# A change to a kernel

A Trainium2 kernel in raw Bass. Each change is traced through the code before it is run; then its result is given, and at the end why.

## The inputs

From the reference program:

~~~python
D_MODEL = 1024
BATCH = 1
SEQ = 256
DEPTH = 1
CHUNK = 64
EPS = 1e-6
LRU_WIDTH = D_MODEL
LRU_HEADS = 8
LRU_HEAD_DIM = LRU_WIDTH // LRU_HEADS
LRU_CONV = 4
LRU_C = 8.0
CONV_WIDTH = D_MODEL
CONV_GROUPS = 8
CONV_K = 3
N_BRANCHES = 2
IN_COLS = 2 * LRU_WIDTH + 3 * CONV_WIDTH + N_BRANCHES * D_MODEL
PEER_HEADS = 8
PEER_NKEYS = 128
PEER_N = PEER_NKEYS * PEER_NKEYS
PEER_DKEY = 256
PEER_HALF = PEER_DKEY // 2
PEER_TOPK = 16
PEER_BLOCK = 128
DEPTH_2 = 2
N_MIXERS = 4
ROPE_THETA = 500000.0
Q_BLOCK = 128
LN_EPS = 1e-5
RMS_EPS = 1e-6
MAX_POS_OFFSET = 4096
DIFF_HEADS = 8
DIFF_HEAD_DIM = 64
FOX_HEADS = 16
FOX_HEAD_DIM = 64
MLA_HEADS = 16
MLA_NOPE = 64
MLA_ROPE = 32
MLA_V = 64
MLA_Q_RANK = 384
MLA_KV_RANK = 256
MOBA_HEADS = 16
MOBA_HEAD_DIM = 64
MOBA_BLOCK = 256
MOBA_TOPK = 3
MOBA_Q_CHUNK = 32
PARTIAL_ROT = 64 // 4
D_FF = 2816
CONV_WIDTH_2 = 3
DEEPNORM_ALPHA = (2 * DEPTH_2) ** 0.25
DEEPNORM_BETA = (8 * DEPTH_2) ** -0.25
_drawn_inputs = setup_inputs
def setup_inputs(seed=0):
    out = dict(first_inputs(seed))
    for name, value in second_inputs(seed + 1).items():
        if name != "x":
            out[name + "_2"] = value
    return out
def setup_inputs(seed=0):
    import zlib
    import numpy as np
    out = dict(_drawn_inputs(seed))
    spreads = {}
    factors = {'b_a': 37.703,
     'b_x': 25.341,
     'diff_lambda_q2_2': 8.0,
     'diff_lambda_k2_2': 8.0,
     'diff_subln_g_2': 86.277,
     'ffn_conv_b_2': 8.0,
     'diff_lambda_q1_2': 64.0,
     'diff_lambda_k1_2': 8.0}
    for name, (base, spread) in spreads.items():
        noise = np.random.default_rng([zlib.crc32(name.encode()), seed]).standard_normal(out[name].shape)
        drawn = base * np.exp(spread * noise) if base else spread * noise
        out[name] = __import__('jax').numpy.asarray(drawn.astype(out[name].dtype))
    for name, factor in factors.items():
        out[name] = (out[name] * factor).astype(out[name].dtype)
    return out
~~~

## The kernel

This version passes the check below. Parts that the changes do not touch are left out, as marked.

~~~python
import math
from contextlib import ExitStack
import numpy as np
import concourse.bass as bass
from concourse import mybir
F32 = mybir.dt.float32
F32R = mybir.dt.float32r
I32 = mybir.dt.int32
U32 = mybir.dt.uint32
ALU = mybir.AluOpType
ACT = mybir.ActivationFunctionType
AX = mybir.AxisListType
SEQ, D = 256, 1024
PARTS = 128
TB = SEQ // PARTS
KC = D // PARTS
HALF = 512
EPS_RMS, EPS_LN = 1e-6, 1e-5
MIX_GROUPS = 7
HEADS, NKEYS, TOPK = 8, 128, 16
D_FF = 2816
FF_CHUNKS = D_FF // PARTS
ALPHA = 4 ** 0.25
LAMBDA_INIT = 0.8 - 0.6 * math.exp(0.0)
SCALE = 64 ** -0.5
MASKED = -1e30
GELU_C, GELU_A = math.sqrt(2.0 / math.pi), 0.044715
TWO_PI_PARTS = (6.28125, 0.0019350051879882812, 3.019916050561733e-07)
ROUND = 1.5 * 2.0 ** 23
G1, CA, CAB, BA, BX, LAM, CB, G2, SP4, NSP4, HBA, HBX = 0, 1, 5, 6, 7, 8, 9, 12, 13, 14, 15, 16
NP = 17
IDENT, PERM, IOTA, FREQ, HSEL = 0, 128, 256, 384, 385
NCONST = 401
EARLY_OF_ROUND = (3, 4, 4, 9)
EARLY = sum(EARLY_OF_ROUND)
LATE = NKEYS - EARLY
ARENA = 32768
class Chain:
    def __init__(self, eng, sem):
        self.eng, self.sem, self.base, self.n = eng, sem, 0, 0
        self.it, self.per = None, 0
    def enter(self, it, per, rounds_before=0):
        self.it, self.per = it, per
        self.start, self.first = self.base + self.n, rounds_before
        self.base, self.n = self.start, 0
    def leave(self, rounds):
        assert self.n == self.per, (self.n, self.per)
        self.base, self.n, self.it = self.start + rounds * self.per, 0, None
    def step(self, ins):
        ins.then_inc(self.sem, 1)
        self.n += 1
        return ins
    def wait(self):
        if self.it is None:
            self.eng.wait_ge(self.sem, self.base + self.n)
        else:
            self.eng.wait_ge(self.sem, (self.it - self.first) * self.per + (self.base + self.n))
    def link(self, ins):
        self.step(ins)
        self.wait()
STREAM = [("mix", 8 * KC), ("mix_out", KC), ("query", 16), ("expert", NKEYS + LATE),
          ("diff_v", KC), ("diff_qk", 16), ("diff_out", KC), ("ffn0", 3 * FF_CHUNKS),
          ("fox_f", 1), ("fox_v", KC), ("fox_qk", 16), ("fox_out", KC), ("ffn1", 3 * FF_CHUNKS)]
TOTAL = sum(n for _, n in STREAM)
RING = 4
def start_of(phase):
    count = 0
    for name, n in STREAM:
        if name == phase:
            return count
        count += n
    raise KeyError(phase)
class Piece:
    def __init__(self, phase, k, it=0, per=0):
        assert per % RING == 0 or isinstance(it, int)
        self.n = (start_of(phase) if phase else 0) + k
        self.it, self.per = it, per
        if isinstance(it, int):
            self.n, self.it, self.per = self.n + it * per, 0, 0
    @property
    def slot(self):
        return self.n % RING
    @property
    def before(self):
        return self.n // RING if isinstance(self.it, int) else self.it * (self.per // RING) + self.n // RING
    @property
    def count(self):
        return self.n // RING + 1 if isinstance(self.it, int) else self.it * (self.per // RING) + (self.n // RING + 1)
    @property
    def loads(self):
        return 16 * self.count if isinstance(self.it, int) else self.it * (16 * self.per // RING) + 16 * (self.n // RING + 1)
    def later(self, k):
        p = Piece(None, 0)
        p.n, p.it, p.per = self.n + k, self.it, self.per
        return p
def piece_u(j, it=0):
    return Piece("expert", j if j < 3 else 2 * j - 2, it, 8)
def piece_v(j, it=0):
    return Piece("expert", 2 * j + 3, it, 8) if j < LATE - 3 else Piece("expert", j + LATE, it, 4)
def piece_gate(l, n, it=0):
    return Piece(f"ffn{l}", 3 * n - 1 if n else 0, it, 12)
def piece_up(l, n, it=0):
    return Piece(f"ffn{l}", 3 * n if n else 1, it, 12)
def piece_out(l, n, it=0):
    return Piece(f"ffn{l}", 3 * n + 4 if n < FF_CHUNKS - 1 else 3 * n + 2, it, 12)
def build(nc, x, w_mix, w_gate, w_out, w_query, keys, u_tab, v_tab, diff_qk, diff_v, diff_out,
# ... lines 107 to 109 left out
    with ctx:
        def sb(name, shape, dt=F32):
            return ctx.enter_context(nc.sbuf_tensor(name, shape, dt))
        def sem(name):
            return ctx.enter_context(nc.semaphore(name))
# ... lines 115 to 128 left out
        ps = ctx.enter_context(nc.psum_tensor("ps", [PARTS, 8 * HALF], F32))
        def bank(b, lo=0, n=HALF):
            return ps[:, b * HALF + lo:b * HALF + lo + n]
        def cols(t, p, lo=0, n=D):
            return t[:, p.slot * D + lo:p.slot * D + lo + n]
        def part(lo, n):
            return arena[:, lo:lo + n]
        def at(t, start, n):
            return t[:, bass.ds(start, n)]
        def chunk_of(t, k):
            return t[:, k * SEQ:(k + 1) * SEQ]
        def weights_of(token, j, j_end):
            return arena[:, :].rearrange("p (j t) -> p j t", t=SEQ)[:, j:j_end, bass.ds(token, 4)].rearrange("p j t -> p t j")
        def coefficients(j, it):
            return coef[j % 2] if j < LATE else at(arena, it * (4 * SEQ) + j * SEQ, SEQ)
        def act_tokens(g):
            return (3,) if g % 2 == 0 else (2, 3)
        def scattered(g):
            return bank(g).rearrange("p (t j) -> p t j", t=4)
        def turned_part(t, n):
            return t[:, :].rearrange("p (c t) -> p c t", c=KC)[:, 4 * (n % 2):4 * (n % 2) + 4, n // 2 * PARTS:(n // 2 + 1) * PARTS]
# ... lines 150 to 171 left out
        M_OUT = 0
# ... lines 173 to 191 left out
        best = part(7744, 64)
        sel = part(7808, 3 * SEQ)
        expsum = part(8576, 32)
        early_u = [part(9216 + D * n, D) for n in range(4)]
# ... lines 196 to 230 left out
        turned_high, xc_high, merged_high, coef_high = (
            sem(n) for n in ("turned_high", "xc_high", "merged_high", "coef_high"))
        xc_low, merged_low, coef_low = (sem(n) for n in ("xc_low", "merged_low", "coef_low"))
        dve_steps, act_steps = sem("dve_steps"), sem("act_steps")
        pool_ready = sem("pool_ready")
# ... lines 236 to 244 left out
        q_ready, score_done, sc_ready, sc_used = (sem(n) for n in ("q_ready", "score_done", "sc_ready", "sc_used"))
        shifted_ready, exp_ready, sel_ready, sel_turned, chosen_ready = (
            sem(n) for n in ("shifted_ready", "exp_ready", "sel_ready", "sel_turned", "chosen_ready"))
        one_hots_ready, act_one_hots_ready = sem("one_hots_ready"), sem("act_one_hots_ready")
        distance_ready, scat_done, w_written = sem("distance_ready"), sem("scat_done"), sem("w_written")
        gelu_ready, coef_ready = sem("gelu_ready"), sem("coef_ready")
        xf_ready, early_done, early_gelu, early_weighed = (
            sem(n) for n in ("xf_ready", "early_done", "early_gelu", "early_weighed"))
        early_loaded = [sem(f"early_loaded{n}") for n in range(4)]
        angle_ready, rope_ready, lamdot_ready, lamexp_ready = (
# ... lines 255 to 264 left out
        def rounds(eng, n, body):
            body(0)
            with eng.Fori(1, n) as it:
                body(it)
        def opening(it):
            return isinstance(it, int) and it == 0
        def following(it, e):
            return (it, 1) if e == 0 else (it + 1, 0)
        GROUP_BANKS = (4, 0, 1, 4)
        def two_left(it):
            return not (isinstance(it, int) and it == HEADS // 2 - 1)
        def all_pairs(eng, body, n=4, chain=None, steps=0):
            body(0, 0)
            body(0, 1)
            with eng.Fori(1, n - 1) as it:
                if chain:
                    chain.enter(it, steps, 1)
                body(it, 0)
                body(it, 1)
            if chain:
                chain.leave(n - 2)
            body(n - 1, 0)
            body(n - 1, 1, last=True)
        def expert_steps(eng, step):
            step(0, 0)
            with eng.Fori(0, (LATE - 4) // 4) as it:
                for j in range(1, 5):
                    step(j, it)
            step(LATE - 3, 0)
            with eng.Fori(0, EARLY // 4) as it:
                for j in range(LATE - 2, LATE + 2):
                    step(j, it)
            for j in range(NKEYS - 2, NKEYS):
                step(j, 0)
        def ffn_steps(eng, step, chain=None, steps=0):
            step(0, 0)
            with eng.Fori(0, 4) as it:
                if chain:
                    chain.enter(it, 4 * steps)
                for n in range(1, 5):
                    step(n, it)
            if chain:
                chain.leave(4)
            for n in range(17, FF_CHUNKS):
                step(n, 0)
        @block.sync
        def _(sp):
            def load(p, src, n=D):
                if not (isinstance(p.before, int) and p.before == 0):
                    sp.wait_ge(slot_low[p.slot], p.before)
                sp.dma_start(cols(raw, p, 0, n), src).then_inc(slot_loaded[p.slot], 16)
            def pick(t, i):
                return t[i] if isinstance(i, int) else t[bass.ds(i, 1)].rearrange("o p n -> (o p) n")
            def mix_round(c):
                for g in range(MIX_GROUPS):
                    if opening(c) and g == 2:
                        sp.dma_start(params[:, :], params_in).then_inc(small_loaded, 16)
                        sp.dma_start(lambdas, lambdas_in.partition_broadcast(PARTS)).then_inc(small_loaded, 16)
                        sp.dma_start(subln[:, :], subln_in.partition_broadcast(PARTS)).then_inc(small_loaded, 16)
                    load(Piece("mix", g, c, 8), pick(w_mix[g], c))
                load(Piece("mix", 7, c, 8), pick(w_gate, c), 2 * PARTS)
            sp.dma_start(h_tok[:, D:2 * D], x[:, 1, :]).then_inc(x_loaded[1], 16)
            rounds(sp, KC, mix_round)
            sp.dma_start(ffn_params[:, :], ffn_params_in).then_inc(ffn_params_loaded, 16)
            sp.dma_start(keysT, keys).then_inc(keys_loaded, 16)
            for k in range(KC):
                load(Piece("mix_out", k), w_out[k])
            p = 0
            for it, early in enumerate(EARLY_OF_ROUND):
                for q in range(4 * it, 4 * it + 4):
                    load(Piece("query", q), w_query[q])
                if it == 3:
                    for j in range(3):
                        load(piece_u(j), u_tab[j])
                if it == 0:
                    sp.wait_ge(merged_ready, KC)
                for p in range(p, p + early):
                    if p >= 4:
                        sp.wait_ge(early_done, p - 3)
                    sp.dma_start(early_u[p % 4], u_tab[LATE + p]).then_inc(early_loaded[p % 4], 16)
                p += 1
                if it == 0:
                    sp.wait_ge(h_ready, TB)
                    sp.dma_start(h_saved, h_tok[:, :]).then_inc(h_kept, 16)
            def expert_step(j, it):
                if j == NKEYS - 2:
                    sp.wait_ge(coef_low, LATE)
                    sp.wait_ge(h_kept, 16)
                    sp.dma_start(h_back, h_saved).then_inc(h_back_loaded, 16)
                    sp.dma_start(rope[:, 0:SEQ].bitcast(I32), positions_in.partition_broadcast(PARTS)).then_inc(pos_loaded, 16)
                    sp.dma_start(mask, mask_in).then_inc(mask_loaded, 16)
                load(piece_v(j, it), pick(v_tab, it * 4 + j))
                if j < LATE - 3:
                    load(piece_u(j + 3, it), pick(u_tab, it * 4 + (j + 3)))
                if opening(it) and j == 0:
                    sp.wait_ge(one_hots_ready, SEQ // 4)
                    sp.wait_ge(act_one_hots_ready, SEQ // 4)
            expert_steps(sp, expert_step)
            def attention_weights(kind, v_src, qk_src, out_src):
                if kind == "fox":
                    load(Piece("fox_f", 0), fox_f)
                for k in range(KC):
                    load(Piece(f"{kind}_v", k), v_src[k])
                with sp.Fori(0, 4) as it:
                    for n in range(4):
                        load(Piece(f"{kind}_qk", n, it, 4), pick(qk_src, it * 4 + n))
                for k in range(KC):
                    load(Piece(f"{kind}_out", k), out_src[k])
            def ffn_weights(l):
                def step(n, it):
                    if n < FF_CHUNKS - 1:
                        load(piece_gate(l, n + 1, it), pick(ffn_in[l], it * 8 + (2 * n + 2)))
                        load(piece_up(l, n + 1, it), pick(ffn_in[l], it * 8 + (2 * n + 3)))
                    load(piece_out(l, n, it), pick(ffn_out[l], it * 4 + n))
                load(piece_gate(l, 0), ffn_in[l][0])
                load(piece_up(l, 0), ffn_in[l][1])
                ffn_steps(sp, step)
            attention_weights("diff", diff_v, diff_qk, diff_out)
            ffn_weights(0)
            attention_weights("fox", fox_v, fox_qk, fox_out)
            ffn_weights(1)
            for b in range(TB):
                sp.wait_ge(normed, 6 * TB + b + 1)
                sp.dma_start(out[:, b, :], h_tok[:, b * D:(b + 1) * D]).then_inc(stored, 16)
            sp.wait_ge(stored, 16 * TB)
        @block.gpsimd
        def _(pool):
            pool.memset(stats[:, :], -0.5).then_inc(pool_ready, 1)
            def inverse_roots(first, last):
                for n in range(TB * first, TB * last):
                    b = slice(n % TB, n % TB + 1)
                    pool.wait_ge(var_ready, n + 1)
                    pool.tensor_tensor(rstd[:, b], var[:, b], halfpow[:, b], ALU.pow).then_inc(rstd_ready, 1)
            pool.wait_ge(pool_ready, 1)
            inverse_roots(0, 3)
            pool.memset(ones256, 1.0).then_inc(pool_ready, 1)
            s = att_sems[0]
            with pool.Fori(0, HEADS) as it:
                pool.wait_ge(s["ovar_ready"], it + 1)
                pool.tensor_tensor(orstd, ovar, halfpow2, ALU.pow).then_inc(s["orstd_ready"], 1)
            inverse_roots(3, 4)
            pool.memset(bias_rows, 0.0).then_inc(pool_ready, 1)
            inverse_roots(4, 7)
        @block.scalar
        def _(a):
            chain = Chain(a, act_steps)
            a.dma_start(h_tok[:, 0:D], x[:, 0, :]).then_inc(x_loaded[0], 16)
            a.dma_start(consts[:, :], consts_in).then_inc(consts_loaded, 16)
            def load_rows(first, n):
                for r in range(n):
                    a.dma_start(rows[:, r * D:(r + 1) * D], rows_in[first + r:first + r + 1, :].partition_broadcast(PARTS)
                                ).then_inc(rows_loaded, 16)
            def sum_squares(k, centred):
                for b in range(TB):
                    if k >= 1:
                        a.wait_ge(h_ready, TB * (k - 1) + b + 1)
                    else:
                        a.wait_ge(x_loaded[b], 16)
                    bias = negmean[:, b:b + 1] if centred else 0.0
                    squares_of_h = tmp if k < 2 else part(15360, TB * D)
                    a.activation(squares_of_h[:, b * D:(b + 1) * D], h_tok[:, b * D:(b + 1) * D], ACT.Square,
                                 bias=bias, accum_out=sumsq[:, b:b + 1]).then_inc(sumsq_ready, 1)
            def take_high(p, n=D):
                a.wait_ge(slot_loaded[p.slot], p.loads)
                if not (isinstance(p.before, int) and p.before == 0):
                    a.wait_ge(slot_done[p.slot], p.before)
                a.activation(cols(high, p, 0, n), cols(raw, p, 0, n), ACT.Copy).then_inc(slot_high[p.slot], 1)
            def ahead(p, n=D):
                if p.n + RING < TOTAL:
                    take_high(p.later(RING), n)
            def evacuate_turned(k, gain=None):
                for n in range(4):
                    a.wait_ge(turned, 4 * k + n + 1)
                    if gain is None:
                        ins = a.activation(turned_part(xh, n), bank(n).rearrange("p (c t) -> p c t", c=4), ACT.Copy)
                    else:
                        for i in range(4):
                            c = 4 * (n % 2) + i
                            ins = a.activation(turned_part(xh, n)[:, i], bank(n, i * PARTS, PARTS), ACT.Copy,
                                               scale=params[:, c * NP + gain:c * NP + gain + 1])
                    ins.then_inc(turned_high, 1)
# ... lines 446 to 453 left out
            a.wait_ge(lam_neg, 1)
            a.activation(part(mx + 4200, KC), part(mx + 4200, KC), ACT.Exp, scale=-1.0).then_inc(lam_exp, 1)
            a.wait_ge(lamdot_ready, 1)
            a.activation(lam2, lam2, ACT.Exp).then_inc(lamexp_ready, 1)
            def take_root(n):
                a.wait_ge(m_ready, n)
                a.activation(root, msq, ACT.Sqrt, scale=0.25).then_inc(root_ready, 1)
            def merged_high_part(c):
                a.wait_ge(merged_ready, c + 1)
                a.activation(chunk_of(xh, c), part(M_OUT + c * SEQ, SEQ), ACT.Copy).then_inc(merged_high, 1)
            def mix_round(c, last=False):
                later = not opening(c)
                piece = [Piece("mix", g, c, 8) for g in range(8)]
                for g in range(3):
                    ahead(piece[g])
                if later:
                    take_root(c)
                    a.wait_ge(cv_done, c)
                a.activation(vb_sb, bank(1, 0, SEQ), ACT.Copy).then_inc(vb_ready, 1)
                a.wait_ge(xc_ready, c + 1)
                if later:
                    a.wait_ge(slot_done[3], piece[7].later(-8).count)
                a.activation(chunk_of(yh, 0), xc, ACT.Copy).then_inc(xc_high, 1)
                ahead(piece[3], 2 * PARTS)
                ahead(piece[4])
                if later:
                    a.wait_ge(ga_used, c)
                a.activation(sq, bank(3, 0, SEQ), ACT.Square).then_inc(sq_ready, 1)
                ahead(piece[5])
                a.wait_ge(inner_ready, c + 1)
                a.activation(tg, inner, ACT.Tanh, scale=GELU_C).then_inc(tg_ready, 1)
                ahead(piece[6])
                if later:
                    a.wait_ge(tm_used, c)
                a.activation(tm, bank(4), ACT.Tanh, scale=0.5).then_inc(tm_ready, 1)
                if last:
                    for k in range(KC - 1):
                        merged_high_part(k)
                ahead(piece[7])
                a.wait_ge(pst_ready, c + 1)
                if later:
                    a.wait_ge(merged_ready, c)
                a.activation(tr, bank(5, 0, SEQ), ACT.Tanh, scale=0.5, bias=pst[:, HBA:HBA + 1])
                a.activation(ti, bank(5, SEQ, SEQ), ACT.Tanh, scale=0.5, bias=pst[:, HBX:HBX + 1]).then_inc(ri_ready, 1)
                a.wait_ge(ri_ready, c + 1)
                a.activation(tt, tr, ACT.Tanh, scale=pst[:, SP4:SP4 + 1], bias=pst[:, SP4:SP4 + 1]).then_inc(tt_ready, 1)
                a.activation(decay, tr, ACT.Exp, scale=pst[:, NSP4:NSP4 + 1],
                             bias=pst[:, NSP4:NSP4 + 1]).then_inc(decay_ready, 1)
            mix_round(0)
            with a.Fori(1, KC - 1) as it:
                mix_round(it)
            mix_round(KC - 1, last=True)
            take_root(KC)
            merged_high_part(KC - 1)
            for c in range(KC):
                ahead(Piece("mix_out", c))
            sum_squares(1, False)
            evacuate_turned(1, G2)
            early = 0
            for it in range(4):
                for q in range(4):
                    p = Piece("query", 4 * it + q)
                    a.wait_ge(slot_done[p.slot], p.count)
                    if it >= 1:
                        a.wait_ge(score_done, it)
                    a.activation(qs[:, q * SEQ:(q + 1) * SEQ], bank(4 + q, 0, SEQ), ACT.Copy).then_inc(q_ready, 1)
                    if 4 * it + q < 15:
                        ahead(p)
                a.wait_ge(score_done, it + 1)
                if it >= 2:
                    a.wait_ge(sc_used, it - 1)
                for b in range(TB):
                    ins = a.activation(sc[it % 2][:, b * HALF:(b + 1) * HALF], bank(2 * (it % 2) + b), ACT.Copy)
                ins.then_inc(sc_ready, 1)
                for early in range(early, early + EARLY_OF_ROUND[it]):
                    a.wait_ge(early_done, early + 1)
                    a.activation(part((LATE + early) * SEQ, SEQ), bank(4 + early % 4, 0, SEQ), ACT.Gelu_apprx_tanh
                                 ).then_inc(early_gelu, 1)
                early += 1
            a.wait_ge(shifted_ready, 1)
            a.activation(sel[:, 0:SEQ], sel[:, 0:SEQ], ACT.Exp).then_inc(exp_ready, 1)
            v0, u0 = piece_v(0), piece_u(0)
            take_high(v0)
            ahead(u0)
            for b in range(2):
                a.wait_ge(sel_turned, b + 1)
                n = (2 - b) * SEQ
                a.activation(chosen[:, b * HALF:b * HALF + n], bank(b, 0, n), ACT.Copy).then_inc(chosen_ready, 1)
            a.activation(minus_weight, bank(0, 0, SEQ), ACT.Copy, scale=-1.0).then_inc(chosen_ready, 1)
            a.wait_ge(chosen_ready, 3)
            def distances(token, g):
                for u in act_tokens(g):
                    ins = a.activation(distance[2 * (g % 2) + u - 2], iota, ACT.Abs, scale=-1.0,
                                       bias=at(chosen, token + (2 * SEQ + u), 1))
                ins.then_inc(distance_ready, 1)
            def act_one_hots(token, g, n):
                a.wait_ge(distance_ready, n)
                for u in act_tokens(g):
                    ins = a.activation(one_hot_w[g % 2][:, u * PARTS:(u + 1) * PARTS], distance[2 * (g % 2) + u - 2], ACT.Relu,
                                       scale=at(minus_weight, token + u, 1), bias=at(chosen, token + u, 1))
                ins.then_inc(act_one_hots_ready, 1)
            def scatter_round(it, last=False):
                for g in range(4):
                    if not (last and g >= 2):
                        distances(it * 16 + (4 * g + 8), g)
                    a.wait_ge(scat_done, it * 4 + (g + 1))
                    a.activation(weights_of(it * 16 + 4 * g, 0, LATE), scattered(g)[:, :, 0:LATE], ACT.Copy).then_inc(w_written, 1)
                    if not (last and g >= 2):
                        act_one_hots(it * 16 + (4 * g + 8), g, it * 4 + (g + 3))
            a.wait_ge(h_kept, 16)
            for g in range(2):
                distances(4 * g, g)
                act_one_hots(4 * g, g, g + 1)
            with a.Fori(0, SEQ // 16 - 1) as it:
                scatter_round(it)
            scatter_round(SEQ // 16 - 1, last=True)
            def gelu_block(j, it=0, first=False):
                p = piece_u(j, it)
                a.wait_ge(slot_done[p.slot], p.count)
                if not first:
                    a.wait_ge(coef_low, it * 4 + (j - 1))
                a.activation(coef[j % 2], bank(4 + j % 4, 0, SEQ), ACT.Gelu_apprx_tanh).then_inc(gelu_ready, 1)
            def coef_high_part(j, it=0, first=False):
                if j < LATE:
                    a.wait_ge(coef_ready, it * 4 + (j + 1))
                if not first:
                    p = piece_v(j - 2, it)
                    a.wait_ge(slot_done[p.slot], p.count)
                a.activation(chunk_of(yh, j % 2), coefficients(j, it), ACT.Copy).then_inc(coef_high, 1)
            def expert_step(j, it):
                if j + 2 < LATE:
                    gelu_block(j + 2, it)
                if j < LATE - 2:
                    ahead(piece_v(j, it))
                if j + 2 < NKEYS:
                    coef_high_part(j + 2, it)
                if j >= LATE - 2:
                    ahead(piece_v(j, it))
                if j + 3 < LATE:
                    ahead(piece_u(j + 3, it))
            a.wait_ge(scat_done, SEQ // 4)
            gelu_block(0, first=True)
            gelu_block(1, first=True)
            coef_high_part(0, first=True)
            coef_high_part(1, first=True)
            for j in (1, 2):
                ahead(piece_u(j))
            expert_steps(a, expert_step)
            load_rows(0, 1)
            a.dma_start(fbias[0:16, :], forget_bias_in).then_inc(bias_loaded, 16)
            sum_squares(2, False)
            evacuate_turned(2)
            load_rows(1, 2)
            a.wait_ge(angle_ready, 1)
            a.activation(rope, angles, ACT.Sin).then_inc(rope_ready, 1)
            def turned_group_high(k, g):
                a.wait_ge(turned, 4 * k + g + 1)
                a.activation(xh[:, g * HALF:(g + 1) * HALF], bank(GROUP_BANKS[g]), ACT.Copy).then_inc(turned_high, 1)
            def attention(kind, s, k_turn):
                if kind == "fox":
                    ahead(Piece("fox_f", 0))
                    a.wait_ge(fz_ready, 1)
                    a.activation(fz_e, fz_e, ACT.Exp, scale=-1.0).then_inc(fexp_ready, 1)
                for k in range(KC):
                    ahead(Piece(f"{kind}_v", k))
# ... lines 619 to 621 left out
                def qk_out(it, e):
                    k_piece = Piece(f"{kind}_qk", 2 * e + 1, it, 4)
                    a.wait_ge(slot_done[k_piece.slot], k_piece.count)
                    if not opening(it):
                        a.wait_ge(s["rope_done" if kind == "diff" else "scores_done"], it * 2 + (e - 1))
                    a.activation(qk[e], bank(4), ACT.Copy).then_inc(s["qk_ready"], 1)
                def exponentials(it, e):
                    a.wait_ge(s["max_ready"], it * 2 + (e + 1))
                    for m in range(4):
                        ins = a.activation(pr[:, m * SEQ:(m + 1) * SEQ], sm[:, m * SEQ:(m + 1) * SEQ], ACT.Exp,
                                           scale=SCALE, bias=nb4[:, m:m + 1], accum_out=l4[:, m:m + 1])
                    ins.then_inc(s["probs_ready"], 1)
# ... lines 634 to 677 left out
                def hidden(n, it=0, first=False):
                    ahead(piece_gate(l, n, it))
                    a.wait_ge(s["conv_ready"], it * 4 + (n + 1))
                    a.activation(act[n % 2], conv[n % 2], ACT.Silu).then_inc(s["silu_ready"], 1)
                    ahead(piece_up(l, n, it))
                    a.wait_ge(s["hid_ready"], it * 4 + (n + 1))
                    if not first:
                        p = piece_out(l, n - 2, it)
                        a.wait_ge(slot_done[p.slot], p.count)
                    a.activation(chunk_of(yh, n % 2), hid[n % 2], ACT.Copy).then_inc(s["hid_high"], 1)
                def step(n, it):
                    if n + 1 < FF_CHUNKS:
                        hidden(n + 1, it, first=(opening(it) and n == 0))
                    ahead(piece_out(l, n, it))
# ... lines 692 to 701 left out
            attention("fox", att_sems[1], 6)
            sum_squares(5, True)
            evacuate_turned(7)
            load_rows(7, 2)
            ffn(1)
            sum_squares(6, True)
        @block.tensor
        def _(pe):
            def turn(k, src, norm=None):
                for n in range(4):
                    t = n // 2
                    if norm is not None:
                        pe.wait_ge(normed, TB * norm + t + 1)
                    for i in range(4):
                        c = 4 * (n % 2) + i
                        ins = pe.transpose(bank(n, i * PARTS, PARTS), src[:, t * D + c * PARTS:t * D + (c + 1) * PARTS], ident)
                    ins.then_inc(turned, 1)
            def products(dst, left, right, start, stop):
                pe.matmul(dst, left[1], right[0], start=start, stop=False)
                pe.matmul(dst, left[0], right[1], start=False, stop=False)
                return pe.matmul(dst, left[0], right[0], start=False, stop=stop)
            def project_in(p, dst):
                pe.wait_ge(slot_low[p.slot], p.count)
                for k in range(KC):
                    ins = products(dst, (cols(high, p, k * PARTS, PARTS), cols(low, p, k * PARTS, PARTS)),
                                   (chunk_of(xh, k), chunk_of(xl, k)), k == 0, k == KC - 1)
                ins.then_inc(slot_done[p.slot], 1)
            def project_out(p, src_high, src_low, k, first, last, norm_next=False):
                pe.wait_ge(slot_low[p.slot], p.count)
                for t in range(TB):
                    xs = slice(k * SEQ + t * PARTS, k * SEQ + (t + 1) * PARTS)
                    for half in range(2):
                        pe.matmul(bank(2 * t + half), src_low[:, xs], cols(high, p, half * HALF, HALF), start=first, stop=False)
                    for half in range(2):
                        pe.matmul(bank(2 * t + half), src_high[:, xs], cols(low, p, half * HALF, HALF), start=False, stop=False)
                    for half in range(2):
                        ins = pe.matmul(bank(2 * t + half), src_high[:, xs], cols(high, p, half * HALF, HALF), start=False, stop=last)
                    if norm_next and last and t == 0:
                        ins.then_inc(first_tile_done, 1)
                ins.then_inc(slot_done[p.slot], 1)
            pe.wait_ge(consts_loaded, 16)
            turn(0, tmp, 0)
            pe.wait_ge(xT_ready, 4)
            def mix_round(c):
                later = not isinstance(c, int)
                dsts = [(bank(0, 0, SEQ), xc_ready), (bank(1, 0, SEQ), cv_done), (bank(1, SEQ, SEQ), None),
                        (bank(2, 0, SEQ), bb_used), (bank(3, 0, SEQ), ga_used), (bank(4, 0, SEQ), tm_ready),
                        (bank(4, SEQ, SEQ), None)]
                for g, (dst, free) in enumerate(dsts):
                    if later and free is not None:
                        pe.wait_ge(free, c)
                    project_in(Piece("mix", g, c, 8), dst)
                gate = Piece("mix", 7, c, 8)
                pe.wait_ge(xc_low, c + 1)
                pe.wait_ge(slot_low[gate.slot], gate.count)
                if later:
                    pe.wait_ge(ri_ready, c)
                for n in range(2):
                    ins = products(bank(5, n * SEQ, SEQ), (cols(high, gate, n * PARTS, PARTS), cols(low, gate, n * PARTS, PARTS)),
                                   (chunk_of(yh, 0), chunk_of(yl, 0)), True, True)
                ins.then_inc(slot_done[gate.slot], 1)
            rounds(pe, KC, mix_round)
            for k in range(KC):
                pe.wait_ge(merged_low, k + 1)
                project_out(Piece("mix_out", k), xh, xl, k, k == 0, k == KC - 1, norm_next=True)
            turn(1, tmp, 1)
            pe.wait_ge(xT_ready, 8)
            pe.wait_ge(keys_loaded, 16)
            early = 0
            for it in range(4):
                for q in range(4):
                    if it >= 1:
                        pe.wait_ge(early_gelu, early)
                    project_in(Piece("query", 4 * it + q), bank(4 + q, 0, SEQ))
                if it >= 2:
                    pe.wait_ge(sc_ready, it - 1)
                for q in range(4):
                    pe.wait_ge(q_ready, 4 * it + q + 1)
                    for t in range(TB):
                        ins = pe.matmul(bank(2 * (it % 2) + t, q * PARTS, PARTS),
                                        qs[:, q * SEQ + t * PARTS:q * SEQ + (t + 1) * PARTS],
                                        keysT[:, (4 * it + q) * PARTS:(4 * it + q + 1) * PARTS], start=True, stop=True)
                ins.then_inc(score_done, 1)
                if it == 0:
                    pe.wait_ge(xf_ready, 1)
                for early in range(early, early + EARLY_OF_ROUND[it]):
                    pe.wait_ge(early_loaded[early % 4], 16 * (early // 4 + 1))
                    if early >= 4:
                        pe.wait_ge(early_gelu, early - 3)
                    for k in range(KC):
                        ins = pe.matmul(bank(4 + early % 4, 0, SEQ), early_u[early % 4][:, k * PARTS:(k + 1) * PARTS],
                                        chunk_of(xf, k), start=(k == 0), stop=(k == KC - 1))
                    ins.then_inc(early_done, 1)
                early += 1
            for j in range(3):
                if j == 0:
                    pe.wait_ge(early_gelu, EARLY)
                project_in(piece_u(j), bank(4 + j, 0, SEQ))
            pe.wait_ge(sel_ready, 1)
            for n in range(3):
                for t in range(TB):
                    ins = pe.transpose(bank(n // 2, (n % 2) * SEQ + t * PARTS, PARTS),
                                       sel[:, n * SEQ + t * PARTS:n * SEQ + (t + 1) * PARTS], ident)
                if n != 0:
                    ins.then_inc(sel_turned, 1)
            def scatter_round(it):
                for g in range(4):
                    pe.wait_ge(one_hots_ready, it * 4 + (g + 1))
                    pe.wait_ge(act_one_hots_ready, it * 4 + (g + 1))
                    if not opening(it):
                        pe.wait_ge(early_weighed, it * 4 + (g - 3))
                    for u in range(4):
                        ins = pe.matmul(bank(g, u * PARTS, PARTS), one_hot[g % 2][:, u * PARTS:(u + 1) * PARTS],
                                        one_hot_w[g % 2][:, u * PARTS:(u + 1) * PARTS], start=True, stop=True)
                    ins.then_inc(scat_done, 1)
            rounds(pe, SEQ // 16, scatter_round)
            def expert_step(j, it):
                pe.wait_ge(coef_low, it * 4 + (j + 1))
                project_out(piece_v(j, it), chunk_of(yh, j % 2), chunk_of(yl, j % 2), 0,
                            first=(opening(it) and j == 0), last=(j == NKEYS - 1), norm_next=True)
                if j + 3 < LATE:
                    if not (opening(it) and j == 0):
                        pe.wait_ge(gelu_ready, it * 4 + j)
                    project_in(piece_u(j + 3, it), bank(4 + (j + 3) % 4, 0, SEQ))
            pe.wait_ge(early_weighed, SEQ // 4)
            expert_steps(pe, expert_step)
            turn(2, h_tok, 2)
            def attention(kind, s, k_turn):
                pe.wait_ge(xT_ready, 4 * k_turn)
                if kind == "fox":
                    project_in(Piece("fox_f", 0), bank(7, 0, SEQ))
                for k in range(KC):
                    project_out(Piece(f"{kind}_v", k), xh, xl, k, k == 0, k == KC - 1)
                def project(it, e, n):
                    project_in(Piece(f"{kind}_qk", 2 * e + n, it, 4), bank(4, n * SEQ, SEQ))
                def rotate(it, e):
                    pe.wait_ge(s["qk_ready"], it * 2 + (e + 1))
                    pe.matmul(bank(5), perm, qk[e], start=True, stop=True).then_inc(s["rotated"], 1)
                def scores(it, e):
                    src = (qkr if kind == "diff" else qk)[e]
                    pe.wait_ge(s["rope_done" if kind == "diff" else "qk_ready"], it * 2 + (e + 1))
                    if not opening(it):
                        pe.wait_ge(s["max_ready"], it * 2 + (e - 1))
                    elif e == 0:
                        pe.wait_ge(s["v_ready"], 1)
                        if kind == "fox":
                            pe.wait_ge(bias_ready, 1)
                    for t in range(TB):
                        if kind == "fox":
                            for m in range(2):
                                pe.matmul(bank(2 * e + m, t * SEQ, SEQ), ones,
                                          at(bias_rows, it * 4 * SEQ + (2 * e + m) * SEQ, SEQ), start=True, stop=False)
                        for m in range(2):
                            ins = pe.matmul(bank(2 * e + m, t * SEQ, SEQ), src[64 * m:64 * m + 64, t * PARTS:(t + 1) * PARTS],
                                            src[64 * m:64 * m + 64, SEQ:2 * SEQ], start=(kind == "diff"), stop=True)
                    ins.then_inc(s["scores_done"], 1)
                def turn_group(g):
                    pe.wait_ge(s["o_ready"], 2 * g + 2)
                    for i in range(2):
                        for t in range(TB):
                            lo = t * D + (2 * g + i) * PARTS
                            ins = pe.transpose(bank(GROUP_BANKS[g], i * SEQ + t * PARTS, PARTS), o_tok[:, lo:lo + PARTS], ident)
                    ins.then_inc(turned, 1)
                def output(k):
                    project_out(Piece(f"{kind}_out", k), xh, xl, k, k == 0, k == KC - 1, norm_next=True)
                def pair(it, e, last=False):
                    n1 = it * 2 + (e + 1)
                    if not last and kind == "diff":
                        rotate(*following(it, e))
                    if two_left(it):
                        pe.wait_ge(s["qk_ready"], it * 2 + (e + 2))
                        project(it + 1, e, 0)
                    if not last:
                        scores(*following(it, e))
                    if kind == "diff":
                        pe.wait_ge(s["mixed_ready"], n1)
                        for n, (t, k) in enumerate(((0, 0), (1, 0), (1, 1))):
                            ins = pe.transpose(bank(6, n * PARTS, PARTS), att[:, t * SEQ + k * PARTS:t * SEQ + (k + 1) * PARTS], ident)
# ... lines 880 to 931 left out
            def ffn(l, k_turn):
# ... lines 933 to 935 left out
                def gate_and_up(n, it=0):
                    project_in(piece_gate(l, n, it), bank(4 + 2 * (n % 2), 0, SEQ))
                    project_in(piece_up(l, n, it), bank(5 + 2 * (n % 2), 0, SEQ))
                def step(n, it):
                    if n + 1 < FF_CHUNKS:
                        if not (opening(it) and n == 0):
                            pe.wait_ge(s["hid_ready"], it * 4 + n)
                        gate_and_up(n + 1, it)
                    pe.wait_ge(s["hid_low"], it * 4 + (n + 1))
                    project_out(piece_out(l, n, it), chunk_of(yh, n % 2), chunk_of(yl, n % 2), 0,
                                first=(opening(it) and n == 0), last=(n == FF_CHUNKS - 1), norm_next=True)
# ... lines 947 to 954 left out
        def _(v):
            chain = Chain(v, dve_steps)
            link = chain.link
            def take_low(p, n=D):
                v.wait_ge(slot_high[p.slot], p.count)
                v.tensor_tensor(cols(low, p, 0, n), cols(raw, p, 0, n), cols(high, p, 0, n).bitcast(F32), ALU.subtract
                                ).then_inc(slot_low[p.slot], 1)
            def ahead(p, n=D):
                if p.n + RING < TOTAL:
                    take_low(p.later(RING), n)
            def low_of(dst, src, src_high):
                return v.tensor_tensor(dst, src, src_high.bitcast(F32), ALU.subtract)
# ... lines 967 to 978 left out
            def log1p_of_exp(dst, e, t):
                z, z2 = t
                link(v.tensor_scalar(z, e, 2.0, None, ALU.add))
                link(v.reciprocal(z, z))
                link(v.tensor_tensor(z, z, e, ALU.mult))
                link(v.tensor_tensor(z2, z, z, ALU.mult))
                link(v.tensor_scalar(dst, z2, 1.0 / 15.0, None, ALU.mult))
                for n in (13, 11, 9, 7, 5, 3):
                    link(v.scalar_tensor_tensor(out=dst, in0=dst, scalar=1.0 / n, in1=z2, op0=ALU.add, op1=ALU.mult))
                link(v.scalar_tensor_tensor(out=dst, in0=dst, scalar=1.0, in1=z, op0=ALU.add, op1=ALU.mult))
                link(v.tensor_scalar(dst, dst, 2.0, None, ALU.mult))
            def variance(k, b, eps):
                v.wait_ge(sumsq_ready, TB * k + b + 1)
                v.tensor_scalar(var[:, b:b + 1], sumsq[:, b:b + 1], 1.0 / D, eps, ALU.mult, ALU.add).then_inc(var_ready, 1)
            def tile(t, b):
                return t[:, b * D:(b + 1) * D]
            def rms(k):
                for b in range(TB):
                    variance(k, b, EPS_RMS)
                for b in range(TB):
                    v.wait_ge(rstd_ready, TB * k + b + 1)
                    v.tensor_scalar(tile(tmp, b), tile(h_tok, b), rstd[:, b:b + 1], None, ALU.mult).then_inc(normed, 1)
            def wait_for_tile(k, b, last):
                if b == 0:
                    v.wait_ge(first_tile_done, k)
                else:
                    v.wait_ge(slot_done[last.slot], last.count)
# ... lines 1006 to 1057 left out
            def finish(c, n):
                v.wait_ge(root_ready, n)
                v.wait_ge(decay_ready, n)
                link(v.tensor_tensor(ix, ix, root, ALU.mult))
                link(v.tensor_tensor_scan(msq, decay, ix, 0.0, ALU.mult, ALU.add))
                link(v.tensor_tensor(gate_a, gate_a, msq, ALU.mult))
                v.scalar_tensor_tensor(out=at(arena, c, SEQ), in0=gate_a, scalar=0.5, in1=gate_b,
                                       op0=ALU.mult, op1=ALU.add).then_inc(merged_ready, 1)
            def merged_low_part(c):
                v.wait_ge(merged_high, c + 1)
                low_of(chunk_of(xl, c), part(M_OUT + c * SEQ, SEQ), chunk_of(xh, c)).then_inc(merged_low, 1)
# ... lines 1069 to 1151 left out
            for it in range(4):
# ... lines 1153 to 1156 left out
                def scores(b, q):
                    return sc[it % 2][:, b * HALF + q * PARTS:b * HALF + (q + 1) * PARTS]
                def places(t, b, q, n):
                    return t[:, (b * 4 + q) * 16 + 8 * n:(b * 4 + q) * 16 + 8 * n + 8]
# ... lines 1161 to 1182 left out
                def cd(t, m):
                    return t[:, m * 256:(m + 1) * 256]
                def bp(t, m, n):
                    return t[:, m * 16 + 8 * n:m * 16 + 8 * n + 8]
# ... lines 1187 to 1200 left out
                heads = slice(32 * it, 32 * it + 32)
                sel3 = sel.rearrange("p (n b k) -> p n b k", n=3, b=TB)
                def chosen_of(n):
                    return sel3[:, n, :, heads].rearrange("p b (h k) -> p b h k", h=2)
# ... lines 1205 to 1207 left out
                if it == 3:
                    ins.then_inc(shifted_ready, 1)
                for n, (by, op) in enumerate(((4, ALU.logical_shift_right), (15, ALU.bitwise_and))):
                    link(v.tensor_single_scalar(digit, posu, by, op))
# ... lines 1212 to 1220 left out
                    chain.step(ins)
            v.wait_ge(exp_ready, 1)
            w3 = sel[:, 0:SEQ].rearrange("p (g k) -> p g k", k=16)
            s16 = expsum[:, 0:16]
            link(v.tensor_reduce(s16, w3, AX.X, ALU.add))
# ... lines 1226 to 1228 left out
            take_low(piece_v(0))
            ahead(piece_u(0))
            v.wait_ge(chosen_ready, 2)
            v.wait_ge(h_kept, 16)
            weight, sel_i, sel_j = (chosen[:, n * SEQ:(n + 1) * SEQ] for n in range(3))
            iota4 = iota.unsqueeze(1).to_broadcast([PARTS, 4, PARTS])
            def weigh_early(n, token, g):
                v.wait_ge(w_written, n)
                w = weights_of(token, LATE, NKEYS)
                v.tensor_tensor(w, w, scattered(g)[:, :, LATE:], ALU.mult).then_inc(early_weighed, 1)
            def one_hot_round(it):
                for g in range(4):
# ... lines 1241 to 1255 left out
            def weigh(j, it=0):
                v.wait_ge(gelu_ready, it * 4 + (j + 1))
                v.tensor_tensor(coef[j % 2], coef[j % 2], at(arena, it * 4 * SEQ + j * SEQ, SEQ), ALU.mult).then_inc(coef_ready, 1)
            def coef_low_part(j, it=0):
                v.wait_ge(coef_high, it * 4 + (j + 1))
                low_of(chunk_of(yl, j % 2), coefficients(j, it), chunk_of(yh, j % 2)).then_inc(coef_low, 1)
            def expert_step(j, it):
                if j + 2 < LATE:
                    weigh(j + 2, it)
                if j < LATE - 2:
                    ahead(piece_v(j, it))
                if j + 2 < NKEYS:
                    coef_low_part(j + 2, it)
                if LATE - 2 <= j < NKEYS - 1:
                    ahead(piece_v(j, it))
                if j + 3 < LATE:
                    ahead(piece_u(j + 3, it))
            weigh(0)
            weigh(1)
            coef_low_part(0)
            coef_low_part(1)
            for j in (1, 2):
                ahead(piece_u(j))
            expert_steps(v, expert_step)
            last = piece_v(NKEYS - 1)
# ... lines 1281 to 1339 left out
                def turned_group_low(g):
                    v.wait_ge(turned_high, 4 * k_turn + g + 1)
                    cs = slice(g * HALF, (g + 1) * HALF)
                    low_of(xl[:, cs], bank(GROUP_BANKS[g]), xh[:, cs]).then_inc(xT_ready, 1)
                def rotary(it, e):
                    v.wait_ge(s["rotated"], it * 2 + (e + 1))
                    if not opening(it):
                        v.wait_ge(s["scores_done"], it * 2 + (e - 1))
                    three = lambda t: t.rearrange("p (n t) -> p n t", n=2)
                    v.tensor_tensor(three(rot), three(bank(5)), rope2[1], ALU.mult)
                    link(v.tensor_tensor(three(qkr[e]), three(qk[e]), rope2[0], ALU.mult))
                    v.tensor_tensor(qkr[e], qkr[e], rot, ALU.add).then_inc(s["rope_done"], 1)
# ... lines 1352 to 1368 left out
                def maxima(it, e):
                    v.wait_ge(s["scores_done"], it * 2 + (e + 1))
                    for m in range(2):
                        ins = v.tensor_tensor(sm[:, m * HALF:(m + 1) * HALF], bank(2 * e + m), mask, ALU.add)
                    link(ins)
                    link(v.tensor_reduce(mx4, sm.rearrange("p (m k) -> p m k", m=4), AX.X, ALU.max))
                    v.tensor_scalar(nb4, mx4, -SCALE, None, ALU.mult).then_inc(s["max_ready"], 1)
# ... lines 1376 to 1450 left out
                def step(n, it):
                    if n + 1 < FF_CHUNKS:
                        hidden(n + 1, it)
                        ahead(piece_out(l, n, it))
# ... lines 1455 to 1471 left out
def _in_pieces(w):
    n = w.shape[1] // PARTS
    return w.reshape(KC, PARTS, n, PARTS).transpose(2, 1, 0, 3).reshape(n, PARTS, D)
def _by_feature(v):
    v = v.reshape(-1, v.shape[-1] // PARTS, PARTS)
    return v.transpose(2, 1, 0)
# ... lines 1478 to 1492 left out
def _causal_mask():
    q, k = np.arange(PARTS)[:, None], np.arange(SEQ)[None]
    return np.concatenate([np.where(k <= q + b * PARTS, 0.0, MASKED) for b in range(TB)], 1).astype(np.float32)
def kernel(**inputs):
# ... lines 1497 to 1510 left out
    def qk_pieces(w):
        p = _in_pieces(w[:, :2 * D])
        return p.reshape(2, 8, PARTS, D).transpose(1, 0, 2, 3).reshape(16, PARTS, D)
# ... lines 1514 to 1547 left out
    args = [nc.dram_tensor(k, v.shape, mybir.dt.from_np(v.dtype), kind="ExternalInput").ap() for k, v in arrays.items()]
    out = nc.dram_tensor("out", (PARTS, TB, D), F32, kind="ExternalOutput").ap()
    h_saved = nc.dram_tensor("h_saved", (PARTS, TB * D), F32, kind="Internal").ap()
# ... lines 1551 to 1555 left out
~~~

## The check

Each version is built for the chip and then run in the instruction-level simulator with its race detector on. The run must end, and the outputs must be finite and agree with the reference within bounds. A version can fail by a data race, a semaphore race, a deadlock, NaN or inf, wrong values, a read of memory that it has not written, or a refusal by the build. The simulator fills memory that was never written with NaN and refuses most reads of bytes that still belong to an earlier tile. The race detector takes semaphore waits and drains, with what follows from them, as order. Queue order serves between TensorE's matmuls and transposes, except in the row-tile case below; on another engine it does not order a compute instruction's write after an earlier compute instruction's read, whatever the distance. It also counts as data races, when nothing orders them, two engines on one PSUM bank and 32-partition quadrant, reads included; two matmuls from different row tiles of one tiling mode into one bank and quadrant; and two Pool instructions in which different Q7 cores both read or both write the same 16 partitions, the cores being counted from each operand's start partition. A wait on an engine's compute instruction covers its earlier compute instructions. Most reads of SBUF or PSUM bytes last written under another tensor's name are refused, padding included.

## Change 1, to the kernel above

~~~diff
--- before.py
+++ after.py
@@ -31,7 +31,7 @@
 NP = 17
 IDENT, PERM, IOTA, FREQ, HSEL = 0, 128, 256, 384, 385
 NCONST = 401
-EARLY_OF_ROUND = (3, 4, 4, 9)
+EARLY_OF_ROUND = (4, 4, 5, 7)
 EARLY = sum(EARLY_OF_ROUND)
 LATE = NKEYS - EARLY
 ARENA = 32768
~~~

### Trace

1. The diff has one hunk. `EARLY_OF_ROUND` goes from (3, 4, 4, 9) to (4, 4, 5, 7). It sets how many early expert blocks are loaded, multiplied and gelu'd in each of the four query rounds. It touches the slots `early_u[0..3]` (arena columns 9216 to 13312), banks 4 to 7, and the semaphores `early_loaded`, `early_done` and `early_gelu`.

2. Derived constants. `EARLY` was 3+4+4+9 = 20 and is now 4+4+5+7 = 20, so `LATE` stays 108. `STREAM`, the `Piece` numbers, `coefficients`, `weights_of` and the `EARLY // 4` trip count are unchanged. No shape or address moves, and the space is the same.

3. Block indices. Each loop leaves its variable at the last index and then adds 1. Old rounds held 0-2, 3-6, 7-10, 11-19. New rounds hold 0-3, 4-7, 8-12, 13-19, on SP, TensorE and ScalarE alike.

4. Does block 3 in round 0 collide in PSUM with query 3 in bank 7? TensorE runs the scores first, and these wait `pe.wait_ge(q_ready, 4 * it + q + 1)` up to 4, so ScalarE has read bank 7. In round 1 `pe.wait_ge(early_gelu, early)` asks for 4, so banks 4 to 7 are free before they are projected into. Closed.

5. Is `early_u[3]` (columns 12288 to 13312) free when block 3 is loaded in round 0? Formerly that load stood behind `sp.wait_ge(h_ready, TB)`; now it stands behind `sp.wait_ge(merged_ready, KC)`. What occupies those columns before is in the lines left out, so this stays open and carries no verdict.

6. SP waits, rounds 0 and 1. Blocks 0 to 3 need no `early_done`. Blocks 4 to 7 run `sp.wait_ge(early_done, p - 3)` with values 1 to 4. Those counts come from blocks 0 to 3, which TensorE does in round 0. While SP waits there, query 8 is not yet loaded. ScalarE in round 0 needs, through `ahead(p)`, only queries 4 to 7, which SP loads at the head of round 1. Closed.

7. SP waits, round 2. SP first loads queries 8 to 11, then blocks 8 to 12 with waits for `early_done` 5, 6, 7, 8 and 9. Values 5 to 8 come from blocks 4 to 7, in TensorE round 1. Value 9 comes from block 8, which TensorE does in round 2. Can TensorE reach block 8 while SP stands at the wait for 9, with query 12 not loaded? SP loads query 12 only at the head of its round 3.

8. TensorE round 2 does the four projections, then the score matmuls, each group behind `pe.wait_ge(q_ready, 4 * it + q + 1)`: 9, 10, 11, 12. Only after these come the early blocks, starting with 8.

9. ScalarE round 2, q = 0: it waits for query 8, copies it and raises `q_ready` to 9. Then, as 8 < 15, `ahead(p)` calls `take_high(p.later(RING))`, which is query 12. Its first line is `a.wait_ge(slot_loaded[p.slot], p.loads)`. The `loads` count is that of query 12 in its slot, so query 8's load does not meet it. ScalarE stops here with `q_ready` at 9.

10. The cycle is therefore: SP waits for `early_done` 9 from TensorE block 8; TensorE waits for `q_ready` 10; ScalarE must issue in its own order, and waits for query 12's load; SP issues that load after its wait. No other engine increments `early_done` or loads that piece in the printed lines.

11. Does the old count show the same cycle? Old round 2 loaded blocks 7 to 10 with waits for 4 to 7, and count 7 came from block 6 in round 1, so it was met. Old round 3 waited up to 16, inside its own round. There the ScalarE `ahead` calls for queries 12 to 14 need only `piece_u(0..2)`, which `if it == 3` loads before the blocks, and `4 * it + q < 15` drops the fourth. The new round 3 (waits 10 to 16) has the same cover. Round 2 has no such cover for query 12.

12. Remaining place: the gelu results go to `part((LATE + early) * SEQ, SEQ)`, at the same addresses and only in other rounds. Round 3 would end at block 19, so `early_gelu` 20 matches `EARLY`. Closed.

13. Weighing. The circular wait in round 2 holds on every schedule, since each of its waits stands in a fixed program order. The reuse of `early_u[3]` is only an open possibility on unseen lines. The forecast is a hang in query round 2, with SP at `early_done` 9.

Verdict before the run: it deadlocks (chance of passing: 3 in 100).

### Result

The version deadlocked.

~~~text
DeadlockException: Deadlock detected!
simulate(): machine quiescent with 32 timeline(s) still parked — deadlock:
  Core 0: ACT waits for SP, SP waits for PE, PE waits for ACT.
  The program has branches, so an instruction said to be still to come may never run.
  Core 0: ACT is stuck at I-1212 (EventSemaphore, just before kernel.py:431): slot_loaded0 (Sem100) is 336 and must be >= 352. SP I-195 (DMACopy, kernel.py:315) woul
~~~

## Trying a fix

Steps 7 to 10 found it: ACT at slot_loaded0, 336 against 352, is the wait for query 12, whose load SP holds behind `early_done` 9. SP must issue block 12's load after round 3's queries; the compute counts can stay.

~~~diff
--- before.py
+++ after.py
@@ -331,5 +331,5 @@
                 load(Piece("mix_out", k), w_out[k])
             p = 0
-            for it, early in enumerate(EARLY_OF_ROUND):
+            for it, early in enumerate((4, 4, 4, EARLY - 12)):
                 for q in range(4 * it, 4 * it + 4):
                     load(Piece("query", q), w_query[q])
~~~

SP's round 2 now waits only for counts 5 to 8, all from TensorE round 1, so query 12 is loaded. Block 12 follows queries 12 to 15 and `piece_u(0..2)`; its wait for 9 needs only block 8. TensorE still computes it in round 2. The loads still total 20. The main risk is the early load into `early_u[3]`, with the DVE's left-out lows a smaller one; both seem likely harmless. Chance of passing: 77 in 100.

The patched version passed the check.

The pass confirms that block 12's load, moved behind queries 12 to 15 and `piece_u(0..2)`, breaks the cycle; the patched version was not run on a chip. The patch cures the fault and keeps the compute counts (4, 4, 5, 7). It gives up the load of block 12 in SP's round 2, and leaves SP a second tuple to keep in step. The forecast guessed at the DVE's left-out lines. Its "must" was too strict: in the printed lines `early_done` 9 needs the loads of queries 12 to 14, but not that of query 15, because ScalarE raises `q_ready` to 12 before it waits for query 15.

## Why change 1 failed

The rule is program order with counted waits: SP may wait, before a round's next query loads, only for counts whose producers need none of those loads. Before the change, each of rounds 0 to 2 kept within the four `early_u` slots' lead. A chip would hang too (not run): the Trainium skill's DMA page puts semaphore waits on the issuing sequencer before dispatch, so SP cannot pass its wait.

The trace in hindsight. The forecast was right. Steps 7 to 10 decided it, in a ring of three as the message has it. Step 5 rested on left-out lines: whether `early_u[3]` is free in round 0. The patched version also loads block 3 in round 0 before the `h_ready` wait, and passes; so in the simulator that load meets no fault.

To carry over. When per-round counts of a prefetch change, even if their total stays, recompute the highest completion count that the loading queue waits for in each round, and check that its producer does not depend on a load issued later on that same queue.
